# A change to a kernel

A Trainium2 kernel in raw Bass. Each change is traced through the code before it is run; then its result is given, and at the end why.

## The inputs

From the reference program:

~~~python
D_MODEL = 1024
BATCH = 1
SEQ = 256
DEPTH = 1
SSM_HEADS = 16
SSM_HEAD_DIM = 64
SSM_WIDTH = SSM_HEADS * SSM_HEAD_DIM
SSM_GROUPS = 2
SSM_STATE = 128
CONV_WIDTH = 4
CHUNK = 128
CONV_DIM = SSM_WIDTH + 2 * SSM_GROUPS * SSM_STATE
ATT_HEADS = 16
ATT_HEAD_DIM = 64
ATT_WIDTH = ATT_HEADS * ATT_HEAD_DIM
Q_BLOCK = 128
MIX_WIDTH = SSM_WIDTH + ATT_WIDTH
D_FF = 4 * D_MODEL
SPLITS = [SSM_WIDTH,
          SSM_WIDTH + CONV_DIM,
          SSM_WIDTH + CONV_DIM + SSM_HEADS,
          SSM_WIDTH + CONV_DIM + SSM_HEADS + ATT_WIDTH,
          SSM_WIDTH + CONV_DIM + SSM_HEADS + 2 * ATT_WIDTH,
          SSM_WIDTH + CONV_DIM + SSM_HEADS + 3 * ATT_WIDTH]
IN_COLS = SPLITS[-1] + ATT_HEADS
DEEPNORM_ALPHA = (2.0 * DEPTH) ** 0.25
DEEPNORM_BETA = (8.0 * DEPTH) ** -0.25
LN_EPS = 1e-5
RMS_EPS = 1e-5
DEPTH_2 = 2
N_MIXERS = 4
N_MEM = 256
EPS = 1e-6
NEG = -1e30
D_FF_2 = ((8 * D_MODEL // 3 + 255) // 256) * 256
POOL_WINDOWS = (2, 4, 8, 16)
NSA_HEADS = 16
def setup_inputs(seed=0):
    out = dict(first_inputs(seed))
    for name, value in second_inputs(seed + 1).items():
        if name != "x":
            out[name + "_2"] = value
    return out
def setup_inputs(seed=0):
    import zlib
    import numpy as np
    out = dict(_drawn_inputs(seed))
    spreads = {}
    factors = {'b_ada': 3.237,
     'conv_b': 8.0,
     'ssm_norm_w': 3.103,
     'attn_norm_w': 3.121,
     'ln1_b': 5.349,
     'ln2_b': 5.633,
     'ffn1_norm_2': 5.324,
     'mix_norm_2': 3.997,
     'xattn_norm_2': 8.0,
     'mem_norm_2': 8.0,
     'ffn2_norm_2': 6.377,
     'pool_b_2': 3.204,
     'nsa_cmp_pos_2': 2.68,
     'final_norm_2': 2.804}
    for name, (base, spread) in spreads.items():
        noise = np.random.default_rng([zlib.crc32(name.encode()), seed]).standard_normal(out[name].shape)
        drawn = base * np.exp(spread * noise) if base else spread * noise
        out[name] = __import__('jax').numpy.asarray(drawn.astype(out[name].dtype))
    for name, factor in factors.items():
        out[name] = (out[name] * factor).astype(out[name].dtype)
    return out
~~~

## The kernel

This version passes the check below. Parts that the changes do not touch are left out, as marked.

~~~python
from contextlib import ExitStack
import concourse.bass as bass
from concourse import mybir
F32 = mybir.dt.float32
F32R = mybir.dt.float32r
ACT = mybir.ActivationFunctionType
ALU = mybir.AluOpType
AX = mybir.AxisListType
P = 128
S = 256
D = 1024
KC = D // P
H = 16
# ... lines 14 to 20 left out
HID1 = 4 * D // P
HID2 = 22
RING = 4
SLOT = 2048
AHEAD = 2
SHARE = 8
# ... lines 27 to 34 left out
for _name, _width in _WIDTHS:
    COL[_name] = NPAR
    NPAR += _width
_FFN = lambda l, f: [(f"f{f}in{l}", HID2, SLOT), (f"f{f}out{l}", 16, 11 * P)]
_XMEM = lambda l: [(f"xk{l}", 4, SLOT), (f"xv{l}", 4, SLOT)]
_XATTN = lambda l: [(f"xq{l}", 4, SLOT), (f"xo{l}", 4, SLOT)]
STAGES = (_XMEM(0) + [("dtf", 1, 256), ("xbc", 6, SLOT), ("z", 4, SLOT), ("q", 4, SLOT),
                      ("k", 4, SLOT), ("v", 4, SLOT), ("wouta", 4, SLOT), ("woutb", 4, SLOT),
                      ("ffin", 16, SLOT), ("ffout", 16, SLOT)]
          + _FFN(0, 1) + [("pool", 1, SLOT)] + _XATTN(0) + _FFN(0, 2)
          + _FFN(1, 1) + [("nq", 4, SLOT), ("nkc", 1, SLOT), ("nvc", 1, SLOT),
# ... lines 46 to 52 stand in the diff
    "res": ([("wout", 1), ("ln1", 1), ("ffout", 1), ("ln2", 1), ("f1out0", 1), ("pool", 1), ("xo0", 1),
             ("f2out0", 1), ("f1out1", 1), ("no", 1), ("xo1", 1), ("f2out1", 1)],
            {"hi": 8, "lo": 8, "sq": 8, "acc": 8, "mean": 1, "root": 1}),
    "ffn": ([("ffin", 16), ("f1in0", 22), ("f2in0", 22), ("f1in1", 22), ("f2in1", 22)],
            {k: None for k in ("sg", "h", "hi", "lo")}),
    "mix": ([("ssmt", 1), ("foxt", 1), ("xa0t", 1), ("nsat", 1), ("xa1t", 1)],
            {"y": 1, "tr": 4, "tev": 4, "hi": 8, "lo": 8}),
}
_ODD = {("wout", "hi"): 0, ("wout", "lo"): 0, ("wout", "sq"): 0,
        ("ln1", "sq"): 0, ("ln1", "acc"): 0, ("ln1", "mean"): 0, ("ln1", "root"): 0,
        ("ffout", "hi"): 0, ("ffout", "lo"): 0, ("ffout", "sq"): 0, ("ffin", "sg"): 0,
# ... lines 64 to 72 left out
class Stage:
    def __init__(self, name, slots, size, n0, j0):
        self.name, self.slots, self.size, self.n0, self.j0 = name, slots, size, n0, j0
def plan():
    out, n, j = {}, 0, 0
    for name, slots, size in STAGES:
        out[name] = Stage(name, slots, size, n, j)
        n += slots
        if name != "pool":
            j += slots // 2 if name[:3] == "cmp" or name[0] == "f" and "out" in name else slots
    return out
def build(nc, w, xT_d, memT_d, par_d, rows_d, cond_d, out_d):
    st = plan()
    split_order = [(s, k) for s in st.values() for k in range(s.slots)]
    mem_kv = nc.dram_tensor("mem_kv", (2, P, KC * S), F32).ap()
    ctx = ExitStack()
    with ctx:
        def sb(name, shape, dt=F32, stack=ctx):
# ... lines 91 to 93 left out
        with ExitStack() as a:
            raw = [sb(f"raw{b}", [P, SLOT], F32, a) for b in range(RING)]
        w_lo = [sb(f"w_lo{b}", [P, SLOT], F32R) for b in range(RING)]
        w_hi = [sb(f"w_hi{b}", [P, SLOT], F32R) for b in range(RING)]
# ... lines 98 to 128 left out
        wc = sb("wc", [P, 2, H])
        gates = sb("gates", [P, 2, 48])
        tok = {n: sb("tok_" + n, [P, 2, 32]) for n in ("v", "mag", "e", "den", "y", "y2", "poly", "sp")}
        dt_t = sb("dt_t", [P, 2, H])
        cum = sb("cum", [H, S])
        a_t = sb("a_t", [P, 2, H])
        negA = sb("negA", [P, H])
        dend = sb("dend", [P, H])
        dout = sb("dout", [P, H])
# ... lines 138 to 140 left out
        def place(name, shape, dt, kib):
            with ExitStack() as a:
                if kib:
                    sb(f"pad_{name}", [P, int(kib * 256)], F32, a)
                return sb(name, shape, dt, a)
        gu = [place(f"gu{b}", [P, 2, S], F32, 2 * b) for b in range(2)]
        sg = [place(f"sg{b}", [P, 2 * S], F32, 4 + 2 * b) for b in range(2)]
        hb = [place(f"hb{b}", [P, 2 * S], F32, 8 + 2 * b) for b in range(2)]
        Lm = [place(f"Lm{b}", [P, S], F32, b) for b in range(2)]
        Pr = [place(f"Pr{b}", [P, S], F32, 2 + b) for b in range(2)]
        PT = [place(f"PT{b}", [P, 2, P], F32, 4 + b) for b in range(2)]
        Ot = [place(f"Ot{t}", [P, 512], F32, 6 + 2 * t) for t in range(2)]
# ... lines 153 to 158 stand in the diff
        hid_lo = place("hid_lo", [P, 32, S], F32R, 32)
        T8 = place("T8", [P, KC, S], F32, 64)
        AO = place("AO", [P, 2, D], F32, 72)
        CX = place("CX", [P, 12, S + 4], F32, 0)
        Zs = place("Zs", [P, 2, D], F32, 16)
        XsT = place("XsT", [P, 2, D], F32, 24)
        XB = place("XB", [P, 12, S], F32, 32)
# ... lines 166 to 171 stand in the diff
        xc = place("xc", [P, 2, D], F32, 48)
        Y = place("Y", [P, 2, D], F32, 56)
        BT = place("BT", [P, 2, P], F32, 72)
        xce = place("xce", [P, D], F32, 68)
        CB = place("CB", [P, 4, P], F32, 78)
        qT = place("qT", [P, KC, S], F32, 16)
        qz = [place(f"qz{b}", [P, KC, S], F32, (16, 64)[b]) for b in range(2)]
        kT = place("kT", [P, KC, S], F32, 24)
        V = place("V", [P, 2, D], F32, 48)
        ks = place("ks", [P, 2, G_KV, S], F32, 24)
# ... lines 182 to 190 left out
        Xv = place("Xv", [P, 2, D], F32, 8)
        LC = place("LC", [P, 2, H * NCMP], F32, 52)
# ... lines 193 to 206 left out
        def q(name):
            key = SHARED[name][0] if name in SHARED else name.replace(".", "_")
            if key not in sems:
                sems[key] = sem(key)
            return sems[key]
        def nth(name, count):
            return (SHARED[name][1] if name in SHARED else 0) + count
        s_load = [sem(f"s_load{b}") for b in range(RING)]
        s_hi = sem("s_hi")
        s_lo = sem("s_lo")
        s_mm = sem("s_mm")
        s_ev = [sem(f"s_ev{b}") for b in range(2)]
        s_in = sem("s_in")
        s_par = sem("s_par")
        s_rows = sem("s_rows")
        s_spill = sem("s_spill")
        s_back = sem("s_back")
        s_out = sem("s_out")
# ... lines 225 to 230 stand in the diff
                        "ns": [("xk1", 2), ("xk1", 3), ("xv1", 0)], "nw": [("xv1", 1), ("xv1", 2)]}
        def mem_out(name, slot):
            return Xk[:, 2 * slot:2 * slot + 2, :] if name == "xk1" else Xv[:, :, slot * 256:(slot + 1) * 256]
        def window_sums(own, eng, c0, c1, turns):
            src = T8
            for g, dst in enumerate(turns):
                w_, c = 1 << g, slice(max(c0, 2 * g), c1)
                own(eng.tensor_copy(dst[:, c, 0:w_], src[:, c, 0:w_]))
                own(eng.tensor_tensor(dst[:, c, w_:S], src[:, c, w_:S], src[:, c, 0:S - w_], ALU.add))
                src = dst
# ... lines 241 to 269 left out
        def _(sp):
# ... lines 271 to 277 left out
            for s in st.values():
                turns = s.slots // RING
# ... lines 280 to 287 left out
                if turns >= 2:
                    with sp.Fori(0, turns) as i:
                        for slot in range(RING):
                            load(s, slot, i)
                for slot in range(turns * RING if turns >= 2 else 0, s.slots):
                    load(s, slot)
                    if s.n0 + slot == 1:
                        sp.dma_start(rows[:], rows_d).then_inc(s_rows, 16)
                        sp.dma_start(cond[:], cond_d).then_inc(q("cond_in"), 16)
# ... lines 297 to 306 left out
        def _(pe):
# ... lines 308 to 330 left out
            def gemm_b(s, slot, j, x_h, x_l, width=256, ready=None, k0=0):
                n = s.n0 + slot
                slot_begins(s, slot, j, 0, 4)
                wh = w_hi[n % RING][:, 0:KC * width].rearrange("p (k c) -> p k c", k=KC)
                wl = w_lo[n % RING][:, 0:KC * width].rearrange("p (k c) -> p k c", k=KC)
                for t in range(2):
                    for k in range(KC):
# ... lines 338 to 340 left out
                        last = mm3(G[j % 2][:, t * width:(t + 1) * width], x_h[:, k0 + k, tk], x_l[:, k0 + k, tk],
                                   wh[:, k, :], wl[:, k, :], k == 0, k == KC - 1)
                last.then_inc(s_mm, 1)
            def share(attention_name, at_, x_h, x_l, ready=None):
                turn, part = divmod(at_, SHARE)
# ... lines 346 to 350 left out
                if part == 0:
# ... lines 352 to 354 left out
                for both in range(part * each, (part + 1) * each):
# ... lines 356 to 365 left out
                if part == SHARE - 1:
# ... lines 367 to 392 left out
            def attention(name, heads, hd, keys, qk, pv, beside=None):
                units = [(h, t) for h in range(heads) for t in range(2)]
                per = 512 // hd
                for step in range(len(units) + 2):
                    if step < len(units):
# ... lines 398 to 400 left out
                        qk(h, t, L[step % 2]).then_inc(q(name + ".qk"), 1)
                    if 1 <= step <= len(units):
# ... lines 403 to 412 left out
                        last.then_inc(q(name + ".tp"), 1)
# ... lines 414 to 436 left out
            gemm_b(st["dtf"], 0, st["dtf"].j0, x_hi, x_lo, width=32, ready="h0.lo")
# ... lines 438 to 451 left out
            mm(L[1][:, 0:H], SG[:, P:2 * P], a_t[:, 0, :], start=True, stop=True)
            mm(L[1][:, H:2 * H], U[:], a_t[:, 1, :], start=True, stop=True)
            drop = tok["sp"][:, :, H:2 * H]
            mm(L[1][0:H, P:2 * P], drop[:, 0, :], U[:], start=True, stop=True)
            mm(L[1][0:H, 2 * P:3 * P], drop[:, 0, :], ones[:], start=True, stop=False)
            mm(L[1][0:H, 2 * P:3 * P], drop[:, 1, :], U[:], start=False, stop=True).then_inc(q("ssm.cs"), 1)
# ... lines 458 to 518 left out
            pe.wait_ge(q("fox.bias"), 32)
            attention("fox", H, HD, lambda t: P * (t + 1), qk_fox, lambda h, c: V[:, c, h * HD:(h + 1) * HD],
                      lambda step: share("fox", step, hid_hi, hid_lo, ready="ssmt.lo"))
# ... lines 522 to 528 left out
            def ffn_in(s, ready, after_first=None):
                gemm_a(s, 0, s.j0, x_hi, x_lo, ready=ready)
                if after_first:
                    after_first()
                for slot in range(1, 4):
                    gemm_a(s, slot, s.j0 + slot, x_hi, x_lo)
                turns = s.slots // RING - 1
                with pe.Fori(0, turns) as i:
                    for slot in range(4, 8):
                        gemm_a(s, slot, s.j0 + slot, x_hi, x_lo, i=i)
                for slot in range(4 + 4 * turns, s.slots):
                    gemm_a(s, slot, s.j0 + slot, x_hi, x_lo)
            def ffn_out(s, hidden, chunks, per_slot):
                kn = chunks // 2
                def tile_of(g, i=0, first=False):
                    for part in range(2):
                        if first:
                            pe.wait_ge(q(hidden), nth(hidden, (part + 1) * kn // per_slot))
                        gemm_a(s, 2 * g + part, s.j0 + g, hid_hi, hid_lo, kn=kn, nf=1, k0=part * kn,
                               start=part == 0, stop=part == 1, i=i, groups=2)
# ... lines 549 to 553 left out
            ffn_in(st["ffin"], "ln1.lo")
            ffn_out(st["ffout"], "ffin.lo", HID1, 2)
            mean("ffout", L[0])
            mean8("ffout", L[1], "ffout.sq8")
            def ffn(l, f, before):
                ffn_in(st[f"f{f}in{l}"], before + ".lo", lambda: mean(before, L[0]))
                ffn_out(st[f"f{f}out{l}"], f"f{f}in{l}.lo", HID2, 1)
            def xattn(l, before):
                name = f"xa{l}"
                j = {x: st[f"x{x}{l}"].j0 for x in "qo"}
                for slot in range(4):
                    gemm_a(st[f"xq{l}"], slot, j["q"] + slot, x_hi, x_lo,
                           ready=before + ".lo" if slot == 0 else None)
                    if slot == 0:
                        mean(before, L[0])
# ... lines 569 to 571 left out
                def qk(h, t, bank):
# ... lines 573 to 576 left out
                attention(name, XH, 256, lambda t: S, qk, lambda h, c: Xv[:, c, h * 256:(h + 1) * 256])
# ... lines 578 to 605 left out
            for name, width in (("nvs", 256), ("nvw", 256), ("ng", 48)):
                gemm_b(st[name], 0, st[name].j0, x_hi, x_lo, width=width)
            for b, name in enumerate(("cmpk", "cmpv")):
# ... lines 609 to 622 left out
            for b, name in enumerate(("cmpk", "cmpv")):
# ... lines 624 to 637 left out
            for t in range(2):
                both = L[t][:, 0:H * NCMP].rearrange("p (two c n) -> p c two n", two=2, n=NCMP)
                for c in range(KC):
                    last = mm(both[:, c], qT[:, c, t * P:(t + 1) * P], KD[:, c // 2], start=True, stop=True)
                last.then_inc(q("nc.qk"), 1)
            gemm_a(st["xk1"], 1, st["xk1"].j0 + 1, x_hi, x_lo)
            pe.wait_ge(q("nsa.vc"), 1)
            for t in range(2):
# ... lines 646 to 649 left out
                last.then_inc(q("nc.tp"), 1)
# ... lines 651 to 664 left out
            attention("ns", H, HD, lambda t: P * (t + 1), qk_nsa(ks),
# ... lines 666 to 668 left out
            attention("nw", H, HD, lambda t: P * (t + 1), qk_nsa(kw),
# ... lines 670 to 680 left out
        def _(act):
# ... lines 682 to 697 left out
            def copies(s, outs, func=ACT.Copy, scale=1.0):
                for slot in range(s.slots):
                    splits_to(s.n0 + slot + AHEAD)
                    result(s, slot)
                    act_(outs(slot), tiles2(G[(s.j0 + slot) % 2]), func, scale=scale).then_inc(s_ev[(s.j0 + slot) % 2], 1)
            def row_squares(name, src, junk):
# ... lines 704 to 707 left out
                act_(rtoks[:], rtok[:], ACT.Sqrt, bias=eps1[:], scale=1.0 / D).then_inc(q(name + ".root"), 1)
            def features_hi(name, chunk0, gain=None):
                for b in range(4):
                    act.wait_ge(q(name + ".tr"), nth(name + ".tr", b + 1))
                    for f in range(2):
                        ft = 2 * b + f
                        act_(hid_hi[:, chunk0 + ft, :], T[b % 2][:, f * S:(f + 1) * S], ACT.Copy,
                             scale=pc(gain, ft) if gain else 1.0).then_inc(q(name + ".hi"), 1)
            def beside(attention_name, u, out):
                turn, part = divmod(u, SHARE)
                slots = beside_slots[attention_name]
                if turn < len(slots) and part < 4:
                    name, slot = slots[turn]
                    t, k = split_order[st[name].n0 + slot + AHEAD]
                    n, each = t.n0 + k, t.size // 4
                    c = slice(part * each, (part + 1) * each)
                    if part == 0:
                        act.wait_ge(s_load[n % RING], 16 * (n // RING + 1))
                    last = act_(w_hi[n % RING][:, c], raw[n % RING][:, c], ACT.Copy)
                    if part == 3:
                        last.then_inc(s_hi, 1)
                        at[0] += 1
                if out and part == 0 and 1 <= turn <= len(slots):
                    take_mem(*slots[turn - 1])
# ... lines 732 to 735 left out
            def attention(name, heads, keys, base, beside_=lambda u: None):
                for u in range(2 * heads):
                    h, t = divmod(u, 2)
                    act.wait_ge(q(name + ".l"), nth(name + ".l", u + 1))
                    if u >= 2:
                        act.wait_ge(q(name + ".tp"), nth(name + ".tp", u - 1))
                    nk, col = keys(t), base + t * heads + h
                    act_(Pr[u % 2][:, 0:nk], Lm[u % 2][:, 0:nk], ACT.Exp, bias=nmax[:, col:col + 1], scale=-1.0,
                         accum_out=ssum[:, col:col + 1]).then_inc(q(name + ".p"), 1)
                    beside_(u)
                beside_(2 * heads)
            def hi_and_squares(name, ft, gain, squares=True):
                if gain:
                    act_(x_hi[:, ft, :], X[:, ft, :], ACT.Copy, scale=pc(*gain(ft))).then_inc(q(name + ".hi"), 1)
# ... lines 750 to 760 left out
            def ffn_in(s, before, width, chunks):
                def slot_(slot, i=0):
                    j = s.j0 + slot
                    if chunks == 2:
                        result(s, slot, i)
                        act_(sg[slot % 2][:, :], G[j % 2][:, :], ACT.Relu).then_inc(s_ev[j % 2], 1)
                    else:
                        taken(act, j, i)
                        act_(sg[slot % 2][:, 0:S], gu[slot % 2][:, 0, :], ACT.Silu).then_inc(q(s.name + ".sg"), 1)
                    act.wait_ge(q(s.name + ".h"), nth(s.name + ".h", slot + 1 + i * RING))
                    c0 = chunks * slot + i * (chunks * RING)
                    act_(hid_hi[:, bass.ds(c0, chunks), :], hb[slot % 2][:, 0:width].rearrange("p (k c) -> p k c", k=chunks),
                         ACT.Copy).then_inc(q(s.name + ".hi"), 1)
                for slot in range(4):
                    splits_to(s.n0 + slot + AHEAD)
                    if slot == 0 and before:
                        root(before, L[0][:, 0:S], eps2)
                    slot_(slot)
                turns = (s.slots - AHEAD) // RING - 1
                with act.Fori(0, turns) as i:
                    for slot in range(4, 8):
                        split(s, slot + AHEAD, i)
                        slot_(slot, i)
                at[0] += turns * RING
                for slot in range(4 + 4 * turns, s.slots):
                    splits_to(s.n0 + slot + AHEAD)
                    slot_(slot)
# ... lines 788 to 798 left out
            act_(cond[:], cond[:], ACT.Silu).then_inc(q("cact"), 1)
# ... lines 800 to 808 left out
            def exps():
# ... lines 810 to 812 left out
                act_(tok["e"][:], tok["mag"][:], ACT.Exp, scale=-1.0).then_inc(q("ssm.exp"), 1)
# ... lines 814 to 824 left out
            for slot in range(s.slots):
# ... lines 826 to 852 left out
            act_(dend[:], L[1][:, 0:H], ACT.Exp).then_inc(q("ssm.ex"), 1)
            act_(dout[:], L[1][:, H:2 * H], ACT.Exp).then_inc(q("ssm.ex"), 1)
            act_(cum[:], L[1][0:H, P:3 * P], ACT.Copy).then_inc(q("fox.sum"), 1)
# ... lines 856 to 866 left out
            for slot in range(4):
                splits_to(s.n0 + slot + AHEAD)
                result(s, slot)
                for half in range(2):
                    rows_ = slice(half * HD, half * HD + HD)
                    last = act_(qz[half][rows_, 2 * slot:2 * slot + 2, :], tiles2(G[(s.j0 + slot) % 2])[rows_],
                                ACT.Copy, scale=0.125)
# ... lines 874 to 885 left out
            act_(X[:], X[:], ACT.Copy, scale=ALPHA).then_inc(q("wout.ax"), 1)
            attention("fox", H, lambda t: P * (t + 1), 0, lambda u: beside("fox", u, None))
# ... lines 888 to 890 left out
            def layer_norm(name, s, after, nf, per):
                if name != "wout":
                    act.wait_ge(q("ln1.x"), 1)
                    act_(X[:], X[:], ACT.Copy, scale=ALPHA).then_inc(q(name + ".ax"), 1)
# ... lines 895 to 903 left out
            def after1(ft):
                if ft == 0:
                    act.wait_ge(q("ln1.mod"), 1)
                act_(T8[:, ft, :], X[:, ft, :], ACT.Identity, bias=ln_mod[:, 1, ft:ft + 1], scale=ln_mod[:, 0, ft:ft + 1])\
# ... lines 908 to 910 left out
            def after2(ft):
                if ft % 2 == 0:
                    own(act_(X[:, ft, :], X[:, ft, :], ACT.Identity, bias=pc("ln2_b", ft), scale=pc("ln2_g", ft)))
# ... lines 914 to 917 left out
            ffn_in(st["ffin"], None, 512, 2)
            layer_norm("ffout", st["ffout"], after2, 1, 2)
            def xattn(l, before):
                name = f"xa{l}"
                for slot in range(4):
                    splits_to(st[f"xq{l}"].n0 + slot + AHEAD)
                    if slot == 0:
                        root(before, L[0][:, 0:S], eps2)
# ... lines 926 to 928 left out
            ffn_in(st["f1in0"], "ln2", 256, 1)
# ... lines 930 to 937 left out
            ffn_in(st["f2in0"], "xo0", 256, 1)
            residual("f2out0", st["f2out0"], lambda ft: ("ffn1", 8 + ft), 1, 2)
            ffn_in(st["f1in1"], "f2out0", 256, 1)
# ... lines 941 to 956 left out
            for b, name in enumerate(("nkc", "nvc")):
# ... lines 958 to 961 left out
            for b, (name, dst) in enumerate((("nks", ks), ("nkw", kw))):
                splits_to(st[name].n0 + AHEAD)
                both_halves(st[name], 2 + b, lambda to: dst[:, to], 0)
            for name, out in (("nvs", vs), ("nvw", vw)):
# ... lines 966 to 970 left out
                for t in range(2):
                    last = act_(out[:, t, :], G[s.j0 % 2][:, t * 256:(t + 1) * 256], ACT.Copy, scale=RT[:, t:t + 1])
# ... lines 973 to 976 left out
            for t in range(2):
                last = act_(gates[:, t, :], G[s.j0 % 2][:, t * 48:(t + 1) * 48], ACT.Sigmoid, scale=RT[:, t:t + 1])
            last.then_inc(s_ev[s.j0 % 2], 1)
            for ft in range(KC):
                act_(x_hi[:, ft, :], memN[:, ft, :], ACT.Copy, scale=pc("mem", 8 + ft)).then_inc(q("mem1.hi"), 1)
            for b, name in enumerate(("cmpk", "cmpv")):
# ... lines 983 to 1013 left out
            attention("ns", H, lambda t: P * (t + 1), 32,
                      lambda u: beside("ns", u, True))
            attention("nw", H, lambda t: P * (t + 1), 64,
# ... lines 1017 to 1021 left out
            xattn(1, "no")
            ffn_in(st["f2in1"], "xo1", 256, 1)
            residual("f2out1", st["f2out1"], None, 1, 2)
            root("f2out1", L[0][:, 0:S], eps2)
        @block.vector
        def _(dve):
            v = nc.vector
            own = Chain(dve, "dve_own")
            at, mods = [0], [0]
            def modulation_half(k, f):
                w_, load = mod_buffer(k)
# ... lines 1033 to 1039 stand in the diff
            def modulation():
                for f in range(2):
                    modulation_half(mods[0], f)
                mods[0] += 1
            def gated_update(s, g, nf, per, gate0):
                j = s.j0 + g
                result(s, g * per + per - 1)
                for ft in range(g * nf, g * nf + nf):
                    f = ft - g * nf
                    last = v.scalar_tensor_tensor(X[:, ft, :], G[j % 2][:, f * S:(f + 1) * S],
                                                  mod1[:, gate0 + ft:gate0 + ft + 1], X[:, ft, :], ALU.mult, ALU.add)
                last.then_inc(s_ev[j % 2], 1)
            def modulations_to(count):
                while mods[0] < count:
# ... lines 1054 to 1069 left out
            def splits_over(s):
                for slot in range(s.slots):
# ... lines 1072 to 1091 left out
            def beside(attention_name, step):
                turn, part = divmod(step, SHARE)
                slots = beside_slots[attention_name]
                if turn < len(slots) and part >= 4:
                    name, slot = slots[turn]
                    t, k = split_order[st[name].n0 + slot + AHEAD]
                    n, each = t.n0 + k, t.size // 4
                    c = slice((part - 4) * each, (part - 3) * each)
                    if part == 4:
# ... lines 1101 to 1103 left out
                    if part == 7:
                        last.then_inc(s_lo, 1)
                        at[0] += 1
            def attention(name, heads, hd, keys, masks, base, take, beside_=lambda step: None):
                units = [(h, t) for h in range(heads) for t in range(2)]
                per = 512 // hd
                for step in range(len(units) + 2):
                    if step < len(units):
                        h, t = units[step]
                        nk, col = keys(t), base + t * heads + h
                        dve.wait_ge(q(name + ".qk"), nth(name + ".qk", step + 1))
                        if step >= 2:
                            dve.wait_ge(q(name + ".p"), nth(name + ".p", step - 1))
                        v.tensor_tensor_reduce(out=Lm[step % 2][:, 0:nk], in0=L[step % 2][:, 0:nk], in1=masks(t),
                                               scale=-1.0, scalar=3e38, op0=ALU.add, op1=ALU.min,
                                               accum_out=nmax[:, col:col + 1]).then_inc(q(name + ".l"), 1)
                    if 1 <= step <= len(units):
# ... lines 1121 to 1124 left out
                        dve.wait_ge(q(name + ".tp"), nth(name + ".tp", u + 1))
# ... lines 1126 to 1130 left out
                    beside_(step)
# ... lines 1132 to 1148 left out
            def residual(name, s, nf, per, factor, gain):
# ... lines 1150 to 1161 left out
                        result(s, g * per + per - 1)
                        src = G[j % 2][:, 0:nf * S].rearrange("p (f c) -> p f c", f=nf)
                    for f in range(nf):
                        ft = g * nf + f
                        last = v.scalar_tensor_tensor(X[:, ft, :], src[:, f, :],
                                                      factor if isinstance(factor, float) else factor(ft),
                                                      X[:, ft, :], ALU.mult, ALU.add)
                    last.then_inc(q("pmix.u") if s.name == "pool" else s_ev[j % 2], 1)
                    if gain and g:
                        for f in range(nf):
                            lo((g - 1) * nf + f)
# ... lines 1173 to 1179 stand in the diff
                    v.tensor_tensor(hid_lo[:, bass.ds(c0, chunks), :],
                                    hb[slot % 2][:, 0:width].rearrange("p (k c) -> p k c", k=chunks),
                                    hid_hi[:, bass.ds(c0, chunks), :].bitcast(F32), ALU.subtract)\
                        .then_inc(q(s.name + ".lo"), 1)
                def slot_(slot, split_ahead, i=0):
                    j = s.j0 + slot
                    if chunks == 1:
                        result(s, slot, i)
                        v.tensor_tensor(gu[slot % 2][:], tiles2(G[j % 2]), bc(R[:].unsqueeze(1), [P, 2, S]), ALU.mult)\
                            .then_inc(s_ev[j % 2], 1)
                        split_ahead()
                    if slot:
                        lo(slot - 1, i)
                    if chunks == 1:
                        dve.wait_ge(q(s.name + ".sg"), nth(s.name + ".sg", slot + 1 + i * RING))
                        taken(dve, j, i)
                        other = gu[slot % 2][:, 1, :]
                    else:
                        taken(dve, j, i)
                        other = sg[slot % 2][:, 0:width]
                    v.tensor_tensor(hb[slot % 2][:, 0:width], sg[slot % 2][:, 0:width], other, ALU.mult)\
# ... lines 1201 to 1216 stand in the diff
            own(v.reciprocal(icnt[:], icnt[:]))
            dve.wait_ge(q("mem.sq"), 1)
            for half in (4, 2):
                own(v.tensor_tensor(T8[:, 0:half, :], T8[:, 0:half, :], T8[:, half:2 * half, :], ALU.add))
            v.tensor_tensor(T8[:, 0, :], T8[:, 0, :], T8[:, 1, :], ALU.add).then_inc(q("mem.acc"), 1)
            dve.wait_ge(s_par, 16)
            dve.wait_ge(q("mem.root"), 1)
            own(v.reciprocal(R[:], Rs[:]))
            for ft in range(KC):
                v.scalar_tensor_tensor(T8[:, ft, :], memN[:, ft, :], pc("mem", ft), R[:], ALU.mult, ALU.mult)\
# ... lines 1227 to 1261 left out
            def steps_and_gates():
# ... lines 1263 to 1275 left out
                v.tensor_tensor(a_t[:], dt_t[:], bc(negA[:].unsqueeze(1), [P, 2, H]), ALU.mult).then_inc(q("ssm.a"), 1)
            s = st["xbc"]
            for slot in range(s.slots):
# ... lines 1279 to 1302 left out
            v.tensor_tensor(xce[:].rearrange("p (h d) -> p h d", h=H), xc[:, 0, :].rearrange("p (h d) -> p h d", h=H),
                            bc(dend[:].unsqueeze(2), [P, H, HD]), ALU.mult).then_inc(q("ssm.xce"), 1)
# ... lines 1305 to 1326 left out
            for name in "qkv":
                for slot in range(4):
                    splits_to(st[name].n0 + slot + AHEAD)
                    if mods[0] < 18:
                        modulation()
                    if name == "q" and slot == 1:
                        features_lo("ssmt", 0, "ssm_w")
            causal = lambda t: mask[:, P:2 * P] if t == 0 else mask[:, :]
            biased(16, 24)
            dve.wait_ge(q("wout.ax"), 1)
            def beside_fox(step):
# ... lines 1338 to 1348 stand in the diff
            gated_update(st["wouta"], 3, 2, 1, 16)
            row_scale("foxt", AO)
            features_lo("foxt", 8, "attn_w")
            def layer_norm(name, s, gate0, nf, per):
                if name != "wout":
                    dve.wait_ge(q(name + ".ax"), 1)
                for g in range(KC // nf):
                    splits_to(s.n0 + g * per + per - 1 + AHEAD)
                    gated_update(s, g, nf, per, gate0)
                dve.wait_ge(q(name + ".mean"), nth(name + ".mean", 1))
                for ft in range(KC):
# ... lines 1360 to 1364 left out
            biased(24, 40)
            own(v.tensor_tensor(ln_mod[:, 0, :], par[:, COL["ln1_g"]:COL["ln1_g"] + 8], mod1[:, 32:40], ALU.mult))
            own(v.tensor_tensor(ln_mod[:, 1, :], par[:, COL["ln1_b"]:COL["ln1_b"] + 8], mod1[:, 32:40], ALU.mult))
            v.tensor_tensor(ln_mod[:, 1, :], ln_mod[:, 1, :], mod[:, 24:32], ALU.add).then_inc(q("ln1.mod"), 1)
            layer_norm("wout", st["woutb"], 16, 2, 1)
            for ft in range(KC):
                normalised("wout", ft)
            for ft in range(KC):
                dve.wait_ge(q("ln1.hi"), nth("ln1.hi", ft + 1))
                v.tensor_tensor(x_lo[:, ft, :], T8[:, ft, :], x_hi[:, ft, :].bitcast(F32), ALU.subtract)\
                    .then_inc(q("ln1.lo"), 1)
# ... lines 1376 to 1382 stand in the diff
                normalised("ffout", ft)
            for ft in range(0, KC, 2):
                dve.wait_ge(q("ffout.xn"), ft + 2)
                v.tensor_scalar(X[:, ft + 1, :], X[:, ft + 1, :], pc("ln2_g", ft + 1), pc("ln2_b", ft + 1),
                                ALU.mult, ALU.add).then_inc(q("ln2.odd"), 1)
            for ft in range(KC):
                dve.wait_ge(q("ln2.hi"), nth("ln2.hi", ft + 1))
                v.scalar_tensor_tensor(x_lo[:, ft, :], X[:, ft, :], pc("ffn1", ft), x_hi[:, ft, :].bitcast(F32),
                                       ALU.mult, ALU.subtract).then_inc(q("ln2.lo"), 1)
            def scaled_queries(s, scale, before):
                for slot in range(4):
                    j = s.j0 + slot
                    splits_to(s.n0 + slot + AHEAD)
                    if slot == 0:
                        inverse(before)
                    result(s, slot)
                    v.scalar_tensor_tensor(qT[:, 2 * slot:2 * slot + 2, :], tiles2(G[j % 2]), scale,
                                           bc(R[:].unsqueeze(1), [P, 2, S]), ALU.mult, ALU.mult).then_inc(s_ev[j % 2], 1)
            def xattn(l, before):
                name = f"xa{l}"
                scaled_queries(st[f"xq{l}"], 0.0625, before)
# ... lines 1404 to 1408 left out
            ffn_in(st["f1in0"], "ln2", 256, 1)
# ... lines 1410 to 1426 left out
            ffn_in(st["f2in0"], "xo0", 256, 1)
            residual("f2out0", st["f2out0"], 1, 2, 0.5, lambda ft: ("ffn1", 8 + ft))
            ffn_in(st["f1in1"], "f2out0", 256, 1)
# ... lines 1430 to 1439 left out
            for b, name in enumerate(("nkc", "nvc")):
# ... lines 1441 to 1454 left out
            for b, name in enumerate(("nks", "nkw")):
# ... lines 1456 to 1466 left out
            def gated_take(name, branch):
                def take(half, t):
                    g_ = gates[:, t, 24 * half + branch:24 * half + 24:3]
                    own(v.tensor_tensor(rs[:], rs[:], g_, ALU.mult))
# ... lines 1471 to 1480 left out
            heads = lambda ap: ap.rearrange("p (h n) -> p h n", h=H)
            each = lambda ap: bc(ap.unsqueeze(2), [P, H, NCMP])
            for t in range(2):
                dve.wait_ge(q("nc.qk"), t + 1)
                own(v.tensor_tensor(heads(LC[:, t, :]), heads(L[t][:, 0:H * NCMP]),
                                    bc(cmask[:, t, :].unsqueeze(1), [P, H, NCMP]), ALU.add))
# ... lines 1487 to 1500 left out
            for t in range(2):
                dve.wait_ge(q("nc.tp"), t + 1)
                v.tensor_copy(PT[t][0:HB, :, :], T[t][0:HB, 0:2 * P].rearrange("p (c n) -> p c n", c=2)).then_inc(q("nc.pt"), 1)
            dve.wait_ge(q("nc.o"), 4)
            attention("ns", H, HD, lambda t: P * (t + 1), causal, 32, gated_take("ns", 1),
                      lambda step: beside("ns", step))
            attention("nw", H, HD, lambda t: P * (t + 1), causal, 64, gated_take("nw", 2),
# ... lines 1508 to 1514 left out
            ffn_in(st["f2in1"], "xo1", 256, 1)
# ... lines 1516 to 1521 left out
        def _(pool):
            g_ = nc.gpsimd
            own = Chain(pool, "pool_own")
            def select(out, pattern, cm, op, fill, base=0):
                own(g_.affine_select(out=out, in_=out, compare_op=op, fill=fill, base=base, pattern=pattern,
                                     channel_multiplier=cm))
            def zeros(name, even, odd):
                if name == "fox":
                    pool.wait_ge(q("ssmt.tr"), 4)
                else:
                    pool.wait_ge(s_mm, st["f1out1"].n0 + 16)
                    pool.wait_ge(q("f1out1.acc"), nth("f1out1.acc", KC))
                own(g_.memset(even[HD:P], 0.0))
                own(g_.memset(odd[0:HD], 0.0))
                g_.nop().then_inc(q(name + ".zero"), 1)
            def load_modulation(k):
# ... lines 1538 to 1544 stand in the diff
                           (U, 1.0), (SG, 1.0), (mask, 0.0), (vis, 1.0), (own_rows, 1.0), (cmask, 0.0), (KD, 0.0)):
                last = g_.memset(t_[:], x_)
            own(last)
            select(ident[:], [[-1, P]], 1, ALU.not_equal, 1.0)
            select(U[:], [[1, P]], -1, ALU.is_ge, 0.0)
            select(SG[:, P:2 * P], [[-1, P]], 1, ALU.is_gt, 0.0)
            select(mask[:, P:2 * P], [[-1, P]], 1, ALU.is_ge, NEG)
            select(vis[:], [[0, 1]], 1, ALU.is_ge, 0.0, base=-31)
            for t in range(2):
                select(cmask[:, t, :], [[-16, NCMP]], 1, ALU.is_ge, NEG, base=P * t - 31)
            select(own_rows[:], [[-NCMP, 8]], 1, ALU.is_ge, 0.0)
            select(own_rows[:], [[NCMP, 8]], -1, ALU.is_ge, 0.0, base=NCMP - 1)
            own(g_.iota(icnt[:, 3, :], [[1, 16]], base=1, channel_multiplier=0, allow_small_or_imprecise_dtypes=True))
            for g in range(4):
                last = g_.tensor_scalar(icnt[:, g, :], icnt[:, 3, :], float(2 << g), None, ALU.min)
            own(last)
            g_.nop().then_inc(q("consts"), 1)
            for k in range(MOD_FIRST):
                pool.wait_ge(s_load[min(k, 2) + 1], 16)
                load_modulation(k)
            pool.wait_ge(q("ada"), MOD_FIRST)
            own(g_.memset(CX[:, :, 0:3], 0.0))
            g_.nop().then_inc(q("ssm.pad"), 1)
            pool.wait_ge(q("ssm.a"), 1)
            for u in range(8):
# ... lines 1570 to 1572 left out
                g_.tensor_tensor(AS[u % 2][:], bc(SG[:, P:2 * P].unsqueeze(1), [P, 4, P]),
                                 bc(a_t[:, c, 8 * g + 4 * hq:8 * g + 4 * hq + 4].unsqueeze(2), [P, 4, P]), ALU.mult)\
                    .then_inc(q("ssm.as"), 1)
                if u == 1:
                    pool.wait_ge(q("ssm.xt"), 4)
                    pool.wait_ge(s_rows, 16)
                    for t in range(2):
                        last = g_.tensor_tensor(Y[:, t, :].rearrange("p (h d) -> p h d", h=H),
                                                XsT[:, t, :].rearrange("p (h d) -> p h d", h=H),
                                                bc(rows[:, 48:64].unsqueeze(2), [P, H, HD]), ALU.mult)
                    last.then_inc(q("ssm.dx"), 1)
            def attention_bias():
                own(g_.memset(qz[0][HD:P], 1.0))
                own(g_.memset(qz[1][0:HD], 1.0))
                pool.wait_ge(q("fox.sum"), 1)
                for half in range(2):
# ... lines 1589 to 1598 stand in the diff
                    event(ft)
                    if ft == 0:
                        ins = g_.tensor_copy(acc[:], src[:, 0, :])
                    else:
                        pool.wait_ge(q(name + ".acc"), nth(name + ".acc", ft))
                        ins = g_.tensor_tensor(acc[:], acc[:], src[:, ft, :], ALU.add)
                    ins.then_inc(q(name + ".acc"), 1)
# ... lines 1606 to 1611 stand in the diff
            pool.wait_ge(q("f1out0.acc"), nth("f1out0.acc", KC))
            pool.wait_ge(q("pmix.h"), 2)
            window_sums(own, g_, 0, 4, (wa, wb))
            for g in range(2):
                window_means(own, g_, g)
                g_.nop().then_inc(q(f"pmix.p{g}"), 1)
            squares("pool")
            squares("xo0")
            squares("f2out0")
            squares("f1out1")
            zeros("nsa", ks[:, 0], ks[:, 1])
            zeros("nsa", kw[:, 0], kw[:, 1])
            pool.wait_ge(q("nc.o"), 4)
            for name in ("ns", "nw"):
                for k in range(4):
# ... lines 1627 to 1629 left out
                    g_.tensor_tensor(view, view, Ot[t][:], ALU.add).then_inc(q("nsa.sum"), 1)
# ... lines 1631 to 1642 left out
def _rows(a):
    import numpy as np
    a = np.reshape(a.T, (a.shape[1] // (2 * P), 2, P, D))
    return np.ascontiguousarray(np.transpose(a, (0, 2, 1, 3)).reshape(-1, P, 2 * D))
# ... lines 1647 to 1659 left out
def lay_out(x):
# ... lines 1661 to 1667 left out
    for k, name in enumerate("qkv"):
        out[name] = _slots(w_in[:, 2576 + 1024 * k:3600 + 1024 * k], 256)
    out["wouta"], out["woutb"] = _slots(g("w_out")[0][:D], 256), _slots(g("w_out")[0][D:], 256)
    out["ffin"], out["ffout"] = _slots(g("w_ff_in")[0], 256), _tiles(g("w_ff_out")[0], 2)
# ... lines 1672 to 1682 left out
    for k, name in enumerate(("nkc", "nvc", "nks", "nvs", "nkw", "nvw")):
        out[name] = _slots(nsa[:, 1024 + 256 * k:1280 + 256 * k], 256)
    out["ng"] = _slots(nsa[:, 2560:], 48)
    for k, name in enumerate(("cmpk", "cmpv")):
        w1 = g("nsa_cmp_w1_2")[0, k]
        out[name] = np.concatenate([_slots(w1[:D], 256), _slots(w1[D:], 256)])
# ... lines 1689 to 1706 left out
    cond = np.ascontiguousarray(np.broadcast_to(g("c"), (P, D)))
    return out, _features(g("x")[0]), _features(g("mem_2")[0]), par, rows, cond
def kernel(**inputs):
# ... lines 1710 to 1712 left out
    streams, x, mem, par, rows, cond = lay_out(inputs)
# ... lines 1714 to 1717 left out
        return nc.dram_tensor(name, a.shape, F32, kind="ExternalInput").ap()
    w = {name: given("w_" + name, streams[name]) for name in streams}
    args = [given(n, a) for n, a in (("xT", x), ("memT", mem), ("par_in", par), ("rows_in", rows),
                                 ("cond_in", cond))]
# ... lines 1722 to 1724 left out
    return np.ascontiguousarray(np.transpose(got, (2, 1, 0)).reshape(1, S, D))
~~~

## The check

Each version is built for the chip and then run in the instruction-level simulator with its race detector on. The run must end, and the outputs must be finite and agree with the reference within bounds. A version can fail by a data race, a semaphore race, a deadlock, NaN or inf, wrong values, a read of memory that it has not written, or a refusal by the build. The simulator fills memory that was never written with NaN and refuses most reads of bytes that still belong to an earlier tile.

## Change 1, to the kernel above

~~~diff
--- before.py
+++ after.py
@@ -46,7 +46,7 @@
                           ("nks", 1, SLOT), ("nkw", 1, SLOT), ("nvs", 1, SLOT),
                           ("nvw", 1, SLOT), ("ng", 1, 384), ("cmpk", 2, SLOT),
                           ("cmpv", 2, SLOT)] + _XMEM(1) + [("no", 4, SLOT)] + _XATTN(1) + _FFN(1, 2))
-MOD_SLOTS, MOD_FIRST = 24, 8
+MOD_SLOTS, MOD_FIRST, MOD_LATE = 24, 8, 20
 _FAMILIES = {
     "att": ([("fox", 32), ("xa0", 8), ("ns", 32), ("nw", 32), ("xa1", 8)],
             {k: None for k in ("qk", "l", "p", "tp", "pt", "pv")} | {"o": 4}),
@@ -153,6 +153,7 @@
         AS = [place(f"AS{b}", [P, 4, P], F32, 2 * b) for b in range(2)]
         E = [place(f"E{b}", [P, 4, P], F32, 4 + 2 * b) for b in range(2)]
         cond = place("cond", [P, D], F32, 8)
+        cond_late = place("cond_late", [P, D], F32, 0)
         HG = place("HG", [P, 2, 60], F32, 10)
         work_space = sb("work_space", [P, 12 * 256])
         hid_hi = place("hid_hi", [P, 32, S], F32R, 0)
@@ -166,6 +167,7 @@
         STt = place("STt", [P, 2, 512], F32, 44)
         mod_w = [place(f"mod_w{k}", [P, SLOT], F32, kib) for k, kib in enumerate((8, 40, 0, 32))]
         mod_w2 = [place(f"mod_x{k}", [P, SLOT], F32, kib) for k, kib in enumerate((8, 40))]
+        mod_w3 = [place(f"mod_y{k}", [P, SLOT], F32, kib) for k, kib in enumerate((24, 56))]
         mh = place("mh", [P, KC, S], F32R, 48)
         ml = place("ml", [P, KC, S], F32R, 56)
         V0 = place("V0", [P, 2, D], F32, 16)
@@ -225,6 +227,9 @@
         def mod_buffer(k):
             if k < MOD_FIRST:
                 return mod_w[k % 4], (k % 4, 16 * (k // 4 + 1))
+            if k >= MOD_LATE:
+                k -= MOD_LATE
+                return mod_w3[k % 2], (6 + k % 2, 16 * (k // 2 + 1))
             k -= MOD_FIRST
             return mod_w2[k % 2], (4 + k % 2, 16 * (k // 2 + 1))
         beside_slots = {"fox": [("wouta", 0), ("wouta", 1), ("wouta", 2)],
@@ -1033,7 +1038,8 @@
                 if f == 0:
                     dve.wait_ge(q(f"ada_load{load[0]}"), load[1])
                 part = w_[:, f * D:(f + 1) * D]
-                last = v.tensor_tensor_reduce(out=part, in0=part, in1=cond[:], scale=1.0, scalar=0.0, op0=ALU.mult,
+                c_act = cond if k < MOD_LATE else cond_late
+                last = v.tensor_tensor_reduce(out=part, in0=part, in1=c_act[:], scale=1.0, scalar=0.0, op0=ALU.mult,
                                               op1=ALU.add, accum_out=mod[:, 2 * k + f:2 * k + f + 1])
                 if f == 1:
                     last.then_inc(q("ada"), 1)
@@ -1173,7 +1179,7 @@
                 if gain:
                     for f in range(nf):
                         lo(KC - nf + f)
-            def ffn_in(s, before, width, chunks):
+            def ffn_in(s, before, width, chunks, lead=RING, beside_=None):
                 def lo(slot, i=0):
                     dve.wait_ge(q(s.name + ".hi"), nth(s.name + ".hi", slot + 1 + i * RING))
                     c0 = chunks * slot + i * (chunks * RING)
@@ -1201,16 +1207,18 @@
                         .then_inc(q(s.name + ".h"), 1)
                     if chunks == 2:
                         split_ahead()
-                for slot in range(4):
+                for slot in range(lead):
                     if slot == 0 and before:
                         inverse(before)
                     slot_(slot, lambda: splits_to(s.n0 + slot + AHEAD))
-                turns = (s.slots - AHEAD) // RING - 1
+                    if beside_:
+                        beside_(slot)
+                turns = (s.slots - AHEAD - lead) // RING
                 with dve.Fori(0, turns) as i:
-                    for slot in range(4, 8):
+                    for slot in range(lead, lead + RING):
                         slot_(slot, lambda: split(s, slot + AHEAD, i), i)
                 at[0] += turns * RING
-                for slot in range(4 + 4 * turns, s.slots):
+                for slot in range(lead + RING * turns, s.slots):
                     slot_(slot, lambda: splits_to(s.n0 + slot + AHEAD))
                 lo(s.slots - 1)
             dve.wait_ge(q("consts"), 1)
@@ -1338,11 +1346,10 @@
                 slot, part = divmod(step, SHARE)
                 if part == 0 and 1 <= slot <= 3:
                     gated_update(st["wouta"], slot - 1, 2, 1, 16)
-                if part in (1, 2, 3) and slot < 4:
-                    modulation_half(18 + (3 * slot + part - 1) // 2, (3 * slot + part - 1) % 2)
+                if part in (1, 3) and slot < 2:
+                    modulation_half(18 + slot, part // 2)
                 beside("fox", step)
             attention("fox", H, HD, lambda t: P * (t + 1), causal, 0, plain_take("fox", 8), beside_fox)
-            mods[0] = MOD_SLOTS
             dve.wait_ge(q("fox.o"), nth("fox.o", 4))
             dve.nop().then_inc(q("foxt.in"), 1)
             splits_to(st["wouta"].n0 + 3 + AHEAD)
@@ -1376,7 +1383,9 @@
             for ft in range(KC):
                 last = v.tensor_scalar(X[:, ft, :], X[:, ft, :], pc("ln1_g", ft), pc("ln1_b", ft), ALU.mult, ALU.add)
             last.then_inc(q("ln1.x"), 1)
-            ffn_in(st["ffin"], None, 512, 2)
+            dve.wait_ge(q("cond_late"), 1)
+            ffn_in(st["ffin"], None, 512, 2, 2 * RING,
+                   lambda slot: modulation_half(MOD_LATE + slot // 2, slot % 2))
             biased(40, 48)
             layer_norm("ffout", st["ffout"], 40, 1, 2)
             for ft in range(KC):
@@ -1538,7 +1547,7 @@
                 w_, load = mod_buffer(k)
                 if MOD_FIRST > k >= 4:
                     pool.wait_ge(q("ada"), k - 3)
-                if k >= MOD_FIRST + 2:
+                if k >= MOD_FIRST + 2 and k not in (MOD_LATE, MOD_LATE + 1):
                     pool.wait_ge(q("ada"), k - 1)
                 g_.dma_start(w_[:], w["ada"][k]).then_inc(q(f"ada_load{load[0]}"), 16)
             for t_, x_ in ((ones_d, 1.0 / D), (ones, 1.0), (zero, 0.0), (eps1, EPS1), (eps2, EPS2), (ident, 0.0),
@@ -1589,10 +1598,14 @@
                     g_.dma_start(kz[half][HD - half * HD:HD - half * HD + 1, :, :], cum[half:H:2, :])\
                         .then_inc(q("fox.bias"), 16)
             pool.wait_ge(q("ssmt.in"), 1)
-            for k in range(MOD_FIRST, MOD_SLOTS):
+            for k in range(MOD_FIRST, MOD_LATE):
                 if k == MOD_FIRST + 2:
                     zeros("fox", kz[0], kz[1])
                     attention_bias()
+                load_modulation(k)
+            pool.wait_ge(q("fox.tp"), nth("fox.tp", 2 * H))
+            g_.tensor_copy(cond_late[:], cond[:]).then_inc(q("cond_late"), 1)
+            for k in (MOD_LATE, MOD_LATE + 1):
                 load_modulation(k)
             def sums(name, src, event, count=lambda k: k + 1):
                 for ft in range(KC):
@@ -1606,6 +1619,8 @@
             def squares(name):
                 sums(name, T8, lambda ft: pool.wait_ge(q(name + ".sq"), nth(name + ".sq", ft + 1)))
             sums("wout", X, lambda ft: taken(pool, st["woutb"].j0 + ft // 2))
+            for k in (MOD_LATE + 2, MOD_LATE + 3):
+                load_modulation(k)
             sums("ffout", X, lambda ft: taken(pool, st["ffout"].j0 + ft))
             squares("ln2")
             squares("f1out0")
~~~

### Trace

1. The hunks in order.
- `MOD_LATE = 20` is added beside 24 and 8.
- `cond_late`, [P, 1024] F32, is placed at 0–4 KiB of the 12 KiB work space.
- `mod_w3` is two 8 KiB buffers at 24–32 and 56–64 KiB of the large area.
- `mod_buffer` sends k = 20..23 to them with `ada_load6` and `ada_load7`.
- `modulation_half` picks `cond` or `cond_late`.
- `ffn_in` on Vector gets `lead` and `beside_`, and its `Fori` bounds follow `lead`.
- `beside_fox` keeps only modulations 18 and 19, and `mods[0] = MOD_SLOTS` goes.
- `ffin` waits for `cond_late` and runs halves of 20..23 in its lead.
- Pool's `load_modulation` wait skips 20 and 21.
- Pool's loads are split into 8..19, then 20 and 21 after `fox.tp`, then 22 and 23 after `sums("wout", ...)`.

2. Work-space bytes. `Lm` takes 0–2 KiB, `Pr` 2–4, `PT` 4–6, `cond` 8–12, `gu` 0–4, `sg` 4–8, `hb` 8–12. So `cond_late` shares bytes with `Lm`, `Pr` and `gu`. Can Pool's copy overwrite an `Lm` or `Pr` still in use? It follows `pool.wait_ge(q("fox.tp"), nth("fox.tp", 2 * H))`, the 32nd transpose of 16 heads by 2 row tiles. That transpose reads the last `Pr`, whose Exp read the last `Lm`. Unit 30's transpose is earlier on the Tensor queue, where the Trainium skill's TensorE page says matmuls complete in program order. The bytes are free, and `PT`, still needed by the last pv, lies outside them.

3. Is `cond` still intact when copied? Silu wrote it in place, long before; the `ada` and `fox.tp` chains order that write. `hb` overwrites 8–12 KiB first in ffin, by Vector, after `dve.wait_ge(q("cond_late"), 1)`. `Ot[1]` at 8–10 KiB is also an overlap. The version before the change read `cond` for k = 18..23 up to fox step 27, past the first group of eight heads, whose take would come at about step 17. If fox takes wrote `Ot`, those modulations would already have been spoiled. The printed user of `Ot` is the `ns`/`nw` sum. `cond` holds.

4. Who overwrites `cond_late` before its last read? ffin has `chunks == 2`, so it touches `sg` and `hb`, not `gu`. `gu` is first written in `f1in0`, later on Vector itself. The junk operand of the `foxt` `row_squares` call is left out, so its place is not shown.

5. Load buffers: `mod_w3[0]` is `hid_hi` chunks 24..31, and `mod_w3[1]` is `hid_lo` chunks 24..31. `kT` is at 24–32, `Y` at 56–64; the place of `kz` is left out. Fox queries and keys are read by qk matmuls; the last qk precedes the last transpose on Tensor, so `fox.tp` 32 covers them wherever they lie. `V` is at 48–56, outside. `wout` reads chunks 0..15 only: `features_hi`/`features_lo` use chunk0 0 and 8, hence 0–16 and 32–48 KiB. No printed access conflicts with loads 20 and 21.

6. Can ffin write chunks 24..31 while they hold modulation weights? Slot s writes chunks 2s and 2s+1, so chunk 24 comes at slot 12. Scalar's write waits for `.h` of slot 12, count 13, from Vector. Vector reaches slot 8 only after the halves of slots 0..7, which are (20,0), (20,1), (21,0), ... (23,1). The matching `hid_lo` write waits for `.hi`, which follows that same `.h`. Closed, including the in-place products written to `part`.

7. Semaphore counts by hand. k=20: buffer 0, `ada_load6` at 16. k=21: buffer 1, `ada_load7` at 16. k=22: buffer 0, 32. k=23: buffer 1, 32. Each buffer has its own semaphore, and the reload of 22 waits `ada` ≥ 21, meaning modulation 20 ended; 23 waits 22. So no two loads in flight share a semaphore. Loads 20 and 21 go to buffers with no earlier modulation, so skipping their wait loses nothing. For k=18: 10 → buffer 0, `ada_load4` at 96, waiting `ada` ≥ 17; k=19 waits 18.

8. Could the order deadlock? Modulations to 17 are done before fox, so Pool issues 18 and 19. Vector consumes them at steps 1, 3, 9 and 11 (`part // 2` gives 0 and 1). Pool then stands at `fox.tp`; `fox.bias` and the zeros were already issued at k == 10, so fox needs nothing more from Pool. It then copies, loads 20 and 21, and does the `wout` sums. Vector in ffin slots 0..3 uses 20 and 21, freeing 22 and 23; at slot 4 it waits for 22, which Pool issues without needing anything from later ffin slots. Pool only then takes `sums("ffout", ...)`. No cycle.

9. Loop arithmetic for `lead = 8`, 16 slots: `turns = (16 - 2 - 8) // 4` = 1. Lead splits reach slot 9; the `Fori` covers slots 8..11 with splits 10..13; `at[0]` grows by 4; the tail covers 12..15. In the loop, `lo(slot - 1, i)` starts at 7, which the lead left open. For 22 slots, `(22 - 2 - 4) // 4` = 4, equal to the former `20 // 4 - 1`. Buffer parities stay, since 8 is a multiple of `RING`. Scalar and Tensor keep their own loops over the same counts.

10. Are the modulation values ready where read? `biased(24, 40)` and `ln_mod` use columns up to 39, that is k ≤ 19, done in fox. Columns 40..47 are needed by `biased(40, 48)` after ffin, where 20..23 are done. The body of `biased` is left out. Any wait or catch-up there depending on `mods[0]`, now 18, or on the full `ada` count of 24, cannot be checked; `biased(16, 24)` already runs with only 18 done, so a wait for all 24 is excluded. One visible reader, `if mods[0] < 18`, is satisfied.

11. Operand legality: the Pool copy is SBUF to SBUF, and `cond_late` enters the same reduce with the same shape and dtype, all on partitions 0–127, one quadrant start. The 64 KiB end of `mod_w3` lies inside the area that already reaches 80 KiB. The name is written by Pool before Vector's first read.

12. Weighing: no printed line shows a fault. The riskiest new access is the DMA of modulations 20 and 21 into fox's area with the copy over `Lm`/`Pr`, closed by the `fox.tp` wait; the reuse by `hid` is closed by the `.h` chain. What remains is unseen: the body of `biased` with the removed `mods[0]`, and the `foxt` junk. The forecast is a pass.

Verdict before the run: it passes the check (chance of passing: 77 in 100).

### Result

The version passed the check. It also gave the right result on a Trainium2 chip.

## Why change 1 passed

A near version failed with a data race:

~~~text
RaceCondition: Single-core race (core 0)
READ(cond) without proper synchronization with prior op WRITE(hb0) which is DVE instruction #451, but this READ is only synchronized with DVE instructions through #442.
Prior Instruction I-13035 : DVE TensorTensor wait:S[s_ev1]>=20 out=[dt.float32@hb0_set:[[512, 128], [1, 512]]] in=[dt.float32@sg0_set:[[512, 128], [1, 512]], dt.float32@sg0_set:[[512, 128], [1, 512]]] op=AluOpType.mult  update:S[ffn_h]++1
[cut]
~~~

From that version to this one:

~~~diff
--- before.py
+++ after.py
@@ -154,4 +154,5 @@
         E = [place(f"E{b}", [P, 4, P], F32, 4 + 2 * b) for b in range(2)]
         cond = place("cond", [P, D], F32, 8)
+        cond_late = place("cond_late", [P, D], F32, 0)
         HG = place("HG", [P, 2, 60], F32, 10)
         work_space = sb("work_space", [P, 12 * 256])
@@ -1038,5 +1039,6 @@
                     dve.wait_ge(q(f"ada_load{load[0]}"), load[1])
                 part = w_[:, f * D:(f + 1) * D]
-                last = v.tensor_tensor_reduce(out=part, in0=part, in1=cond[:], scale=1.0, scalar=0.0, op0=ALU.mult,
+                c_act = cond if k < MOD_LATE else cond_late
+                last = v.tensor_tensor_reduce(out=part, in0=part, in1=c_act[:], scale=1.0, scalar=0.0, op0=ALU.mult,
                                               op1=ALU.add, accum_out=mod[:, 2 * k + f:2 * k + f + 1])
                 if f == 1:
@@ -1382,4 +1384,5 @@
                 last = v.tensor_scalar(X[:, ft, :], X[:, ft, :], pc("ln1_g", ft), pc("ln1_b", ft), ALU.mult, ALU.add)
             last.then_inc(q("ln1.x"), 1)
+            dve.wait_ge(q("cond_late"), 1)
             ffn_in(st["ffin"], None, 512, 2, 2 * RING,
                    lambda slot: modulation_half(MOD_LATE + slot // 2, slot % 2))
@@ -1601,5 +1604,6 @@
                     attention_bias()
                 load_modulation(k)
-            pool.wait_ge(q("fox.qk"), nth("fox.qk", 2 * H))
+            pool.wait_ge(q("fox.tp"), nth("fox.tp", 2 * H))
+            g_.tensor_copy(cond_late[:], cond[:]).then_inc(q("cond_late"), 1)
             for k in (MOD_LATE, MOD_LATE + 1):
                 load_modulation(k)
~~~

The weakest place is the activated condition vector. `cond` lies at 8–12 KiB of the work space, and `hb` occupies the same 4 KiB. Modulations 20 to 23 now run inside `ffin`, after each `slot_(slot, ...)`, and slot 0 already writes `hb[0]`, 2 KiB over the first half of `cond`.

The near version read `cond` there. Its message names the pair: READ(cond) against WRITE(hb0), DVE instruction #451, with the read synchronized only through #442. A wait alone would not have mended it, because the product replaces the vector.

This version reads `cond_late` at 0–4 KiB, which `ffin` leaves alone: with `chunks == 2` it uses `sg` and `hb`, not `gu`. `dve.wait_ge(q("cond_late"), 1)` stands before the first `hb` write, so Pool's copy has finished reading `cond`.

The copy lands on `Lm` and `Pr`. The near version's `fox.qk` wait would not have covered the last Exp and transposes; that mix was not run. Count 32 of `fox.tp` does, since each transpose reads a `Pr` made from an `Lm`. The deciding rule is bytes shared by `place` calls, from the code and the message. Before the change every modulation had ended by fox step 27, ahead of ffin's `hb` writes.

The trace in hindsight. Step 3 decided it: `hb` overwrites `cond` first in ffin, after the `cond_late` wait. Step 2 closed the other side with `fox.tp`, and step 4 showed that ffin spares `gu`. Step 2's list of sharers is incomplete: `AS` also lies at 0–4 KiB, but its printed use is in the SSM part, before fox. Step 3 does not name `HG`, placed at 10 KiB over `cond`, whose users are left out. The recount agrees: chunk 24 at slot 12, `ada_load4` at 96 for k = 18, halves at steps 1, 3, 9 and 11, one loop turn.

Step 10 left the body of `biased` open, steps 4 and 5 the `foxt` junk and the place of `kz`. The simulator pass settles these for the simulator, and the chip gave the right result. Step 3's inference that fox takes cannot use `Ot` rested on left-out lines.

To carry over. When work moves from one phase to a later one, list every buffer placed over its operands, and find who writes those bytes between the old place and the new; if the operand is copied, check the copy's destination against its own last readers too.
